# A change to a kernel

A Trainium2 kernel in Tile for eight cores. Each change is traced through the code before it is run; then its result is given, and at the end why.

## The inputs

From the reference program:

~~~python
D_MODEL = 1024
BATCH = 1
SEQ = 512
DEPTH = 1
SSM_HEADS = 16
SSM_HEAD_DIM = 64
SSM_D_INNER = SSM_HEADS * SSM_HEAD_DIM
SSM_GROUPS = 2
SSM_STATE = 128
SSM_CONV_DIM = SSM_D_INNER + 2 * SSM_GROUPS * SSM_STATE
GDN_HEADS = 8
GDN_HEAD_K = 128
GDN_HEAD_V = 128
GDN_K_DIM = GDN_HEADS * GDN_HEAD_K
GDN_V_DIM = GDN_HEADS * GDN_HEAD_V
GDN_QKV_DIM = 2 * GDN_K_DIM + GDN_V_DIM
CONV_K = 4
CHUNK = 64
FFN_HIDDEN = -(-8 * D_MODEL // (3 * 256)) * 256
EPS = 1e-6
IN_SPLIT_SIZES = (SSM_D_INNER, SSM_CONV_DIM, SSM_HEADS,
                  GDN_QKV_DIM, GDN_V_DIM, GDN_HEADS, GDN_HEADS,
                  D_MODEL, D_MODEL)
IN_DIM = sum(IN_SPLIT_SIZES)
IN_SPLIT_IDX = tuple(int(i) for i in np.cumsum(IN_SPLIT_SIZES)[:-1])
kernel_name = "hybrid_ssd_gdn_gated_merge_block"
_first_inputs = setup_float32
_narrow_inputs = setup_float32
~~~

The reference program's inputs, by name, type and shape, before any split over the cores:

~~~text
x: bfloat16 [1, 512, 1024]
norm_mix_w: bfloat16 [1, 1024]
w_in: bfloat16 [1, 1024, 8736]
ssm_conv_w: bfloat16 [1, 4, 1536]
ssm_conv_b: bfloat16 [1, 1536]
ssm_dt_bias: bfloat16 [1, 16]
ssm_a_log: bfloat16 [1, 16]
ssm_d: bfloat16 [1, 16]
ssm_norm_w: bfloat16 [1, 1024]
gdn_conv_w: bfloat16 [1, 4, 3072]
gdn_a_log: bfloat16 [1, 8]
gdn_dt_bias: bfloat16 [1, 8]
gdn_norm_w: bfloat16 [1, 128]
w_proj_ssm: bfloat16 [1, 1024, 1024]
w_proj_gdn: bfloat16 [1, 1024, 1024]
w_out: bfloat16 [1, 1024, 1024]
norm_ffn_w: bfloat16 [1, 1024]
w_ffn_in: bfloat16 [1, 1024, 5632]
w_ffn_down: bfloat16 [1, 2816, 1024]
final_norm_w: bfloat16 [1024]
~~~

## The kernel

This version passes the check below. Parts that the changes do not touch are left out, as marked.

~~~python
from concourse import mybir, bass
from concourse.alu_op_type import AluOpType as A
from concourse.replica_groups import PhysicalAddress, get_dma_mask_from_physical, logical_to_physical_core_id
F = mybir.ActivationFunctionType
BF = mybir.dt.bfloat16
F32 = mybir.dt.float32
SYNC = mybir.DependencyInfo(mybir.DependencyClass.Sync, mybir.DependencyReason.DATA)
NOSYNC = mybir.DependencyInfo(mybir.DependencyClass.NoSync, mybir.DependencyReason.SCHED_ONLY)
C_ZS, C_XS, C_B, C_C, C_DT = 0, 1024, 2048, 2304, 2560
C_Q, C_K, C_V = 2576, 3600, 4624
C_ZG, C_A, C_BETA = 5648, 6672, 6680
C_GS, C_GG = 6688, 7712
# ... lines 13 to 22 left out
def kernel(tc, ins, outs):
    nc = tc.nc
    V, S, PE, G = nc.vector, nc.scalar, nc.tensor, nc.gpsimd
# ... lines 26 to 28 left out
    def nosync(after, before):
        tc.add_manual_dep(after.ins, before.ins.name, NOSYNC, reason="act table phase")
    with tc.sbuf_pool(name="sb", bufs=1) as sb, tc.psum_pool(name="ps", bufs=1) as ps:
        _n = [0]
        def T(shape, dt=BF, name=None, tag=None, bufs=1):
            _n[0] += 1
            if tag:
                return sb.tile(shape, dt, name=name or f"t{_n[0]}", tag=tag, bufs=bufs)
            return sb.tile(shape, dt, name=name or f"t{_n[0]}")
        def TB(shape, dt=BF, name=None):
            return T(shape, dt, name, tag="two_k", bufs=24)
        def TT(shape=(128, 512), dt=BF):
            return T(list(shape), dt, tag="tmp", bufs=5)
        def P(tag, shape, dt=F32, bufs=2):
            _n[0] += 1
            return ps.tile(shape, dt, name=f"p{_n[0]}", tag=tag, bufs=bufs)
        gsR, ggR = T([128, 8, 64], name="gsR"), T([128, 8, 64], name="ggR")
# ... lines 46 to 51 left out
        with tc.collective(replica_groups=[list(range(8))], shared_outs=shared, sems=11) as cc:
            def a2a(dst, src, sem):
                inc = cc.remote_dma_broadcast_einops(dst[:], src[:], remote_sem=cc.sems[sem], rearrange="R p S f -> S p R f")
                cc.wait_inc(cc.sems[sem], inc, acquire=[dst[:]])
            def ag(dst, src, sem, pat):
                inc = cc.remote_dma_broadcast_einops(dst[:], src[:], remote_sem=cc.sems[sem], repeat=pat)
                cc.wait_inc(cc.sems[sem], inc, acquire=[dst[:]])
            ident = T([128, 128], name="ident")
            ones = T([128, 128], name="ones")
# ... lines 61 to 63 left out
            epsc = T([128, 2], F32, name="epsc")
# ... lines 65 to 68 left out
            xt = [TB([128, 1024], name=f"x{c}") for c in range(4)]
# ... lines 70 to 80 left out
            wab = T([128, 8, 4], name="wab")
# ... lines 82 to 86 left out
            alog = T([128, 3], name="alog")
# ... lines 88 to 94 left out
            srow = T([5, 3, 128], name="srow")
# ... lines 96 to 100 left out
            wload("B", grp * 128 + C_B)
            wload("C", grp * 128 + C_C)
            wload("zs", pid * 128 + C_ZS)
            wload("zg", pid * 128 + C_ZG)
            lrow = T([17, 128], name="lrow")
            nc.sync.dma_start(out=lrow[0:8], in_=ins["norm_ffn_w"][0].rearrange("(k p) -> k p", p=128))
            nc.sync.dma_start(out=lrow[8:16], in_=ins["ssm_norm_w"][0].rearrange("(k p) -> k p", p=128))
            nc.sync.dma_start(out=lrow[16:17], in_=ins["gdn_norm_w"][:, :])
            wload("gs", pid * 128 + C_GS)
            nc.sync.dma_start(out=dcol[0:64, :], in_=ins["ssm_d"][:, 0:1].to_broadcast([64, 1]))
            nc.sync.dma_start(out=dcol[64:128, :], in_=ins["ssm_d"][:, 1:2].to_broadcast([64, 1]))
            wload("gg", pid * 128 + C_GG)
            xo = TB([128, 1024], name="xo")
            nc.sync.dma_start(out=xo[0:64], in_=ins["x"][0, bass.ds(pid * 64, 64), :])
            fwb = T([128, 512], name="fwb")
            for h in range(2):
                nc.sync.dma_start(out=fwb[h * 64:(h + 1) * 64, :],
                                  in_=ins["final_norm_w"][h * 512:(h + 1) * 512].unsqueeze(0).to_broadcast([64, 512]))
            bulk = []
            def bload(**kw):
# ... lines 121 to 123 left out
                bulk.append(d)
                return d
            wps, wpg, wo = (T([128, 8, 1024], name=n) for n in ("wps", "wpg", "wo"))
            for t, key in ((wps, "w_proj_ssm"), (wpg, "w_proj_gdn"), (wo, "w_out")):
                src = ins[key][0].rearrange("(k p) c -> p k c", p=128)
                for k in range(8):
                    bload(out=t[:, k], in_=src[:, k])
# ... lines 131 to 136 left out
            G.affine_select(out=tri[:], in_=ones[:], pattern=[[1, 128]], compare_op=A.is_ge, fill=0.0,
                            base=0, channel_multiplier=-1)
            neg = T([128, 128], name="neg")
            V.memset(neg[:], 0.0)
            G.affine_select(out=neg[:], in_=neg[:], pattern=[[1, 128]], compare_op=A.is_ge, fill=-1e30,
                            base=0, channel_multiplier=-1)
            lmask = []
            for l in range(7):
                b = 1 << l
                m = T([128, 128], name=f"lm{l}")
                mv = m[:].rearrange("p (n h r) -> p n h r", h=2, r=b)
                V.memset(m[:], 0.0)
                V.memset(mv[:, :, 1, :], -1.0)
                nb = 128 // (2 * b)
                G.affine_select(out=m[:], in_=m[:], pattern=[[-2 * b, nb], [0, 2 * b]], compare_op=A.is_ge, fill=0.0,
                                base=0, channel_multiplier=1)
                G.affine_select(out=m[:], in_=m[:], pattern=[[2 * b, nb], [0, 2 * b]], compare_op=A.is_ge, fill=0.0,
                                base=b - 1, channel_multiplier=-1)
                lmask.append(m)
            Pb, M = [None], [None]
            for l in range(1, 7):
                MP = TB([128, 2, 4, 128], name=f"MP{l}")
                G.memset(MP[:, 1], 0.0)
                Pb.append(MP[:, 1])
                M.append(MP[:, 0])
            ub = [T([128, 515], name=f"u{i}") for i in range(2)]
# ... lines 163 to 371 stand in the diff
            V.tensor_tensor(Ut, M[0][:], b4(ident), op=A.add)
# ... lines 373 to 440 stand in the diff
                b = 1 << l
                for hf in range(2):
                    hs = slice(hf * 2, hf * 2 + 2)
                    pp = P(TAG[hf], [128, 2, 64])
                    for c in range(2):
# ... lines 446 to 452 stand in the diff
                    for c in range(2):
                        cg = hf * 2 + c
                        if l < 6:
                            rhs = Pb[l][:, cg].rearrange("p (n h r) -> p n h r", h=2, r=b)[:, :, 0, :]
                            PE.matmul(ptu[:, 0, c], lhsT=Ut[:, cg], rhs=rhs, start=True, stop=True)
                    for c in range(2):
                        cg = hf * 2 + c
                        rhs = Ut[:, cg].rearrange("p (n h r) -> p n h r", h=2, r=b)[:, :, 1, :]
                        PE.matmul(ptu[:, 1, c], lhsT=Pb[l][:, cg], rhs=rhs, start=True, stop=True)
                    if l < 6:
                        tv = ev(Tt[:, hs], b, 0)
# ... lines 464 to 490 stand in the diff
            Mh, Cg = [], []
            for h in range(2):
                m = T([128, 4, 128], name=f"Mh{h}")
# ... lines 494 to 513 stand in the diff
                    o = py[h * 64:(h + 1) * 64, c, :]
                    PE.matmul(o, lhsT=xdt[:, c, h, :], rhs=Mh[h][:, c, :], start=True, stop=(c == 0))
                    if c:
                        PE.matmul(o, lhsT=Sm[c][:, h, :], rhs=Cg[h][:, c * 128:(c + 1) * 128], start=False, stop=True)
# ... lines 518 to 575 stand in the diff
            def lact(*a, **kw):
                i = S.activation(*a, **kw)
                nosync(i, pl)
                return i
            lno = T([128, 512], F32, tag="f2k", bufs=2)
            lact(lno[:], pn[:], F.Ln, scale=1.0 / 128, bias=epsc[:, 1:2])
# ... lines 582 to 599 stand in the diff
            xoT = T([128, 8, 64], name="xoT")
            V.tensor_copy(xoT[:], pxo[:])
            sq = TT((128, 8, 64))
            V.tensor_tensor(sq[:], ysR[:], ysR[:], op=A.mult)
            psn = P("ms", [128, 2, 64])
            for g in range(2):
                for r in range(4):
                    PE.matmul(psn[:, g, :], lhsT=ones[:], rhs=sq[:, g * 4 + r, :], start=(r == 0), stop=(r == 3))
            lns = T([128, 2, 64], F32)
            i_ = S.activation(lns[:], psn[:], F.Ln, scale=1.0 / 512, bias=epsc[:, 0:1])
            nosync(i_, pl)
            rs = T([128, 2, 64])
            S.activation(rs[:], lns[:], F.Exp, scale=-0.5)
            ysw = TT((128, 8, 64))
            sn0 = 46
            V.tensor_tensor(ysw[:], ysR[:], cols[:, sn0:sn0 + 8].unsqueeze(2).to_broadcast([128, 8, 64]), op=A.mult)
            ysn = T([128, 2, 4, 64])
            V.tensor_tensor(ysn[:], ysw[:].rearrange("p (g r) f -> p g r f", g=2),
                            rs[:].unsqueeze(2).to_broadcast([128, 2, 4, 64]), op=A.mult)
            def tproj(wt, rhs, hf, tag):
                pm = P(tag, [128, 4, 64])
                for m in range(4):
                    for k in range(8):
                        mm = hf * 4 + m
                        PE.matmul(pm[:, m, :], lhsT=wt[:, k, mm * 128:(mm + 1) * 128], rhs=rhs(k), start=(k == 0), stop=(k == 7))
                return pm
            wd = [[None] * 8 for _ in range(3)]
            dsrc = ins["w_ffn_down"][0].rearrange("(r h) c -> h r c", h=352)
            def wdload(i, gate=None):
                t, r = i // 8, i % 8
                wd[t][r] = TB([128, 1024], name=f"wd{t}_{r}")
                d = bload(out=wd[t][r][0:HS[t]], in_=dsrc[t * 128:t * 128 + HS[t], r])
                if gate is not None:
# ... lines 633 to 635 left out
            m1, m2, mg = TT((128, 8, 64)), TT((128, 8, 64)), T([128, 8, 64], name="mg")
            for hf in range(2):
                hs = slice(hf * 4, hf * 4 + 4)
                pS_ = tproj(wps, lambda k: ysn[:, k // 4, k % 4, :], hf, "mm")
                V.tensor_tensor(m1[:, hs], pS_[:], gsR[:, hs], op=A.mult)
            for hf in range(2):
                hs = slice(hf * 4, hf * 4 + 4)
                pG_ = tproj(wpg, lambda k: ygR[:, k, :], hf, "mm")
                V.tensor_tensor(m2[:, hs], pG_[:], ggR[:, hs], op=A.mult)
                V.tensor_tensor(mg[:, hs], m1[:, hs], m2[:, hs], op=A.add)
            x2b = [T([128, 4, 64], name=f"x2b{i}") for i in range(2)]
            sq2 = TT((128, 8, 64))
            for hf in range(2):
                pm = P("cA" if hf == 0 else "cB", [128, 4, 64])
                for k0 in (0, 4):
                    for m in range(4):
                        mm = hf * 4 + m
                        for k in range(k0, k0 + 4):
                            PE.matmul(pm[:, m, :], lhsT=wo[:, k, mm * 128:(mm + 1) * 128], rhs=mg[:, k, :],
                                      start=(k == 0 and m == 0), stop=(k == 7), skip_group_check=True)
                V.tensor_tensor(x2b[hf][:], pm[:], xoT[:, hf * 4:hf * 4 + 4, :], op=A.add)
                V.tensor_tensor(sq2[:, hf * 4:hf * 4 + 4, :], x2b[hf][:], x2b[hf][:], op=A.mult)
                ag((x2A, x2B)[hf], x2b[hf], 4 + hf, "R p k f -> S p k R f")
            pr2 = P("ms", [128, 64])
# ... lines 660 to 674 left out
            for t in range(3):
                n = HS[t]
                pgu = []
                for gu in range(2):
                    pm = P("mm" if gu == 0 else "ms", [128, 512])
# ... lines 680 to 688 left out
                sg = TT()
# ... lines 690 to 699 left out
            for hf in range(2):
                o = pd[hf * 64:(hf + 1) * 64]
                for m in range(4):
                    PE.matmul(o[:, m * 128:(m + 1) * 128], lhsT=x2b[hf][:, m, :], rhs=ident[:], start=(m == 0), stop=False,
                              skip_group_check=True)
# ... lines 705 to 741 left out
~~~

## The check

Each version is built for the chip and then run in the instruction-level simulator with its race detector on. The run must end, and the outputs must be finite and agree with the reference within bounds. A version can fail by a data race, a semaphore race, a deadlock, NaN or inf, wrong values, a read of memory that it has not written, or a refusal by the build. The simulator fills memory that was never written with NaN and refuses most reads of bytes that still belong to an earlier tile. Tile gives a tile its slot at its first write; tiles of one tag take their slots in the order in which the code first writes them, while other ready work may be reordered; a deadlock over slots is found when the kernel is built.

## Change 1, to the kernel above

~~~diff
--- before.py
+++ after.py
@@ -163,209 +163,203 @@
             for t in ub:
                 V.memset(t[:, 0:3], 0.0)
             S.preload_act_table_set("natural_log_exp_and_others")
-            with tc.manual_schedule(engines={mybir.EngineType.PE, mybir.EngineType.DVE, mybir.EngineType.Activation}):
+            def nv(i):
+                return i.rearrange("p a b -> p (a b)")
+            ss = T([128, 5], F32, name="ss")
+            lnr, rst = T([128, 4], F32), T([128, 4], F32)
+            junkA, junkV = TB([128, 1024]), TB([128, 1024])
+            dr = [T([128, 128], name=f"dr{c}") for c in range(4)]
+            cols = T([128, 64], F32, name="cols")
+            hT = T([128, 8, 512], name="hT")
+            CW = {"q": 8, "k": 12, "v": 16, "xs": 20, "B": 26, "C": 32}
+            diag = {}
+            def mkdiag(nm, eng):
+                diag[nm] = T([128, 4, 128], name="dg_" + nm)
+                for j in range(4):
+                    cw = cols[:, CW[nm] + j:CW[nm] + j + 1]
+                    if eng is V:
+                        V.tensor_scalar(diag[nm][:, j, :], in0=ident[:], scalar1=cw, scalar2=None, op0=A.mult)
+                    else:
+                        G.tensor_scalar(diag[nm][:, j, :], in0=ident[:], scalar1=cw, scalar2=1.0, op0=A.mult, op1=A.mult)
+            def sqA(src, o):
+                S.activation(junkA[:, 0:src.shape[1]], src, F.Square, accum_out=o)
+            def sqV(src, o):
+                V.scalar_tensor_tensor(junkV[:, 0:src.shape[1]], in0=src, scalar=1.0, in1=src, op0=A.mult, op1=A.mult, accum_out=o)
+            def rscale(c):
+                S.activation(lnr[:, c:c + 1], ss[:, c:c + 1], F.Ln, scale=1.0 / 1024, bias=epsc[:, 0:1])
+                S.activation(rst[:, c:c + 1], lnr[:, c:c + 1], F.Exp, scale=-0.5)
+                V.tensor_scalar(dr[c][:], in0=ident[:], scalar1=rst[:, c:c + 1], scalar2=None, op0=A.mult)
+            def proj1(pm, nm, k):
+                PE.matmul(pm[:], lhsT=w[nm][:, k, :], rhs=hT[:, k, :], start=(k == 0), stop=(k == 7))
+            ENG = mybir.EngineType
+            with tc.manual_schedule(engines={ENG.PE, ENG.DVE, ENG.Activation}):
                 pwm = P("mm", [128, 512])
-                for i in range(10):
+                for i in range(12):
                     PE.matmul(pwm[:], lhsT=xt[0][:, 0:128], rhs=xt[0][:, 0:512], start=True, stop=True)
-                ss = T([128, 5], F32, name="ss")
-                lnr, rst = T([128, 4], F32), T([128, 4], F32)
-                junkA, junkV = TB([128, 1024]), TB([128, 1024])
-                def sqA(src, o):
-                    S.activation(junkA[:, 0:src.shape[1]], src, F.Square, accum_out=o)
-                def sqV(src, o):
-                    V.scalar_tensor_tensor(junkV[:, 0:src.shape[1]], in0=src, scalar=1.0, in1=src, op0=A.mult, op1=A.mult, accum_out=o)
-                dr = [T([128, 128], name=f"dr{c}") for c in range(4)]
-                def rscale(c):
-                    S.activation(lnr[:, c:c + 1], ss[:, c:c + 1], F.Ln, scale=1.0 / 1024, bias=epsc[:, 0:1])
-                    S.activation(rst[:, c:c + 1], lnr[:, c:c + 1], F.Exp, scale=-0.5)
-                    V.tensor_scalar(dr[c][:], in0=ident[:], scalar1=rst[:, c:c + 1], scalar2=None, op0=A.mult)
                 sqA(xt[0][:], ss[:, 0:1])
                 sqV(xt[1][:], ss[:, 1:2])
                 rscale(0)
                 sqA(xt[2][:], ss[:, 2:3])
                 rscale(1)
-                sqA(xt[3][:, 0:512], ss[:, 3:4])
-                sqV(xt[3][:, 512:1024], ss[:, 4:5])
+                sqV(xt[3][:, 0:512], ss[:, 3:4])
+                sqA(xt[3][:, 512:1024], ss[:, 4:5])
                 V.tensor_tensor(ss[:, 3:4], ss[:, 3:4], ss[:, 4:5], op=A.add)
                 rscale(2)
                 rscale(3)
                 pc = P("ms", [128, 64], BF)
-                cols = T([128, 64], F32, name="cols")
                 PE.transpose(pc[:, 0:8], nrow[:], ident[0:8, 0:8])
                 for b in range(3):
                     PE.transpose(pc[:, 8 + 4 * b:12 + 4 * b], grow[:, b, :], ident[0:4, 0:4])
                 V.tensor_copy(cols[:, 0:20], pc[:, 0:20])
-                CW = {"q": 8, "k": 12, "v": 16, "xs": 20, "B": 26, "C": 32}
-                diag = {}
-                def mkdiag(nm, eng):
-                    diag[nm] = T([128, 4, 128], name="dg_" + nm)
-                    for j in range(4):
-                        cw = cols[:, CW[nm] + j:CW[nm] + j + 1]
-                        if eng is V:
-                            V.tensor_scalar(diag[nm][:, j, :], in0=ident[:], scalar1=cw, scalar2=None, op0=A.mult)
-                        else:
-                            G.tensor_scalar(diag[nm][:, j, :], in0=ident[:], scalar1=cw, scalar2=1.0, op0=A.mult, op1=A.mult)
-                hT = T([128, 8, 512], name="hT")
                 pab = P("cA", [128, 4, 4])
+                pmk = P("mm", [128, 512])
+                def hproj(k):
+                    proj1(pmk, "k", k)
+                    for c in range(4):
+                        PE.matmul(pab[:, c, :], lhsT=hT[:, k, c * 128:(c + 1) * 128], rhs=wab[:, k, :],
+                                  start=(k == 0 and c == 0), stop=(k == 7), skip_group_check=True)
                 for k in range(8):
-                    pt = P("mm" if k % 2 else "ms", [128, 4, 128])
+                    pt = P("cB" if k % 2 else "ms", [128, 4, 128])
                     for c in range(4):
                         PE.matmul(pt[:, c, :], lhsT=xt[c][:, k * 128:(k + 1) * 128], rhs=dr[c][:], start=True, stop=True)
                     if k % 2:
-                        S.activation(hT[:, k, :], pt[:].rearrange("p a b -> p (a b)"), F.Copy, scale=cols[:, k:k + 1])
+                        S.activation(hT[:, k, :], nv(pt[:]), F.Copy, scale=cols[:, k:k + 1])
                     else:
-                        V.tensor_scalar(hT[:, k, :], in0=pt[:].rearrange("p a b -> p (a b)"), scalar1=cols[:, k:k + 1],
-                                        scalar2=None, op0=A.mult)
+                        V.tensor_scalar(hT[:, k, :], in0=nv(pt[:]), scalar1=cols[:, k:k + 1], scalar2=None, op0=A.mult)
+                    if k >= 3:
+                        hproj(k - 3)
+                for k in (5, 6, 7):
+                    hproj(k)
                 mkdiag("k", V)
-            for k in range(8):
-                for c in range(4):
-                    PE.matmul(pab[:, c, :], lhsT=hT[:, k, c * 128:(c + 1) * 128], rhs=wab[:, k, :],
-                              start=(k == 0 and c == 0), stop=(k == 7), skip_group_check=True)
-            def proj_half(pm, nm, k0, n=4):
-                for k in range(k0, k0 + n):
-                    PE.matmul(pm[:], lhsT=w[nm][:, k, :], rhs=hT[:, k, :], start=(k == 0), stop=(k == 7))
-            pmk = P("mm", [128, 512])
-            proj_half(pmk, "k", 0, 8)
+            man = tc.manual_schedule(engines={ENG.PE})
+            man.__enter__()
+            fillq = []
+            def fill(n=1):
+                for _ in range(n):
+                    if fillq:
+                        fillq.pop(0)()
+            st = {}
+            def f_proj(nm, post):
+                def f(k):
+                    if k == 0:
+                        st[nm] = P("mm", [128, 512])
+                    proj1(st[nm], nm, k)
+                    if k == 7 and post is not None:
+                        post(st[nm])
+                return [lambda k=k: f(k) for k in range(8)]
+            def f_conv(i, nm, post):
+                def f(j):
+                    if j == 0:
+                        st["c" + nm] = P("ms", [128, 512])
+                    PE.matmul(st["c" + nm][:], lhsT=diag[nm][:, j, :], rhs=ub[i][:, j:j + 512], start=(j == 0), stop=(j == 3))
+                    if j == 3:
+                        post(st["c" + nm])
+                return [lambda j=j: f(j) for j in range(4)]
+            def ucopy(i, pm, eng):
+                (S.copy if eng is S else V.tensor_copy)(ub[i][:, 3:515], pm[:])
             u4 = T([128, 4, 4], F32)
             V.tensor_tensor(u4[:, :, 0:3], pab[:, :, 0:3], bias4[:].unsqueeze(1).to_broadcast([128, 4, 3]), op=A.add)
             V.tensor_scalar(u4[:, :, 3], in0=pab[:, :, 3], scalar1=-1.0, scalar2=None, op0=A.mult)
+            ucopy(0, pmk, V)
             ab3, en3, l3, sp3 = (T([128, 4, 4], F32) for _ in range(4))
             ea = T([128, 3], F32)
             S.activation(ab3[:], u4[:], F.Abs)
             S.activation(en3[:], ab3[:], F.Exp, scale=-1.0)
             last_ln = S.activation(l3[:], en3[:], F.Ln, bias=1.0)
-            V.scalar_tensor_tensor(sp3[:], in0=u4[:], scalar=0.0, in1=l3[:], op0=A.max, op1=A.add)
-            gv = T([128, 3, 4], F32, name="gv")
-            ea_i = S.activation(ea[:], alog[:], F.Exp)
-            nosync(ea_i, last_ln)
-            V.scalar_tensor_tensor(gv[:], in0=sp3[:, :, 0:3].rearrange("p c h -> p h c"), scalar=-1.0,
-                                   in1=ea[:].unsqueeze(2).to_broadcast([128, 3, 4]), op0=A.mult, op1=A.mult)
-            ghi, glo = T([128, 3, 4]), T([128, 3, 4])
-            V.tensor_copy(ghi[:], gv[:])
-            V.tensor_tensor(glo[:], gv[:], ghi[:], op=A.subtract)
             pxt = S.preload_act_table_set("exp_and_others")
-            nosync(pxt, ea_i)
+            nosync(pxt, last_ln)
             explist = []
             def xact(*a, **kw):
                 i = S.activation(*a, **kw)
                 nosync(i, pxt)
                 explist.append(i)
                 return i
+            xact(ea[:], alog[:], F.Exp)
+            V.scalar_tensor_tensor(sp3[:], in0=u4[:], scalar=0.0, in1=l3[:], op0=A.max, op1=A.add)
+            gv = T([128, 3, 4], F32, name="gv")
+            V.scalar_tensor_tensor(gv[:], in0=sp3[:, :, 0:3].rearrange("p c h -> p h c"), scalar=-1.0,
+                                   in1=ea[:].unsqueeze(2).to_broadcast([128, 3, 4]), op0=A.mult, op1=A.mult)
+            ghi, glo = T([128, 3, 4]), T([128, 3, 4])
+            V.tensor_copy(ghi[:], gv[:])
+            V.tensor_tensor(glo[:], gv[:], ghi[:], op=A.subtract)
             beta = T([128, 4], F32)
             xact(beta[:], sp3[:, :, 3], F.Exp, scale=-1.0)
-            def ucopy(i, pm, eng):
-                if eng is S:
-                    S.copy(ub[i][:, 3:515], pm[:])
-                else:
-                    V.tensor_copy(ub[i][:, 3:515], pm[:])
-            def conv(i, nm):
-                pcv = P("mm", [128, 512])
-                for j in range(4):
-                    PE.matmul(pcv[:], lhsT=diag[nm][:, j, :], rhs=ub[i][:, j:j + 512], start=(j == 0), stop=(j == 3))
-                return pcv
-            ucopy(0, pmk, V)
-            pmq = P("mm", [128, 512])
-            proj_half(pmq, "q", 0, 8)
+            qf = f_proj("q", lambda pm: ucopy(1, pm, V))
+            for f in qf[0:4]:
+                f()
+            KQ = T([128, 2, 512], name="KQ")
+            def tsilu(dst, pcv):
+                th = T([128, 512], F32, tag="f2k", bufs=2)
+                xact(th[:], pcv[:], F.Tanh, scale=0.5)
+                V.scalar_tensor_tensor(dst, in0=th[:], scalar=1.0, in1=pcv[:], op0=A.add, op1=A.mult)
+            for f in f_conv(0, "k", lambda pcv: tsilu(KQ[:, 0, :], pcv)):
+                f()
             mkdiag("q", V)
+            for f in qf[4:8]:
+                f()
             pg = P("cB", [128, 2, 12])
             for i, m in enumerate((tri, ones)):
-                PE.matmul(pg[:, i, :], lhsT=m[:], rhs=ghi[:].rearrange("p a b -> p (a b)"), start=True, stop=False)
-                PE.matmul(pg[:, i, :], lhsT=m[:], rhs=glo[:].rearrange("p a b -> p (a b)"), start=False, stop=True)
-            cc3 = T([128, 3, 12], F32, name="cc3")
-            V.tensor_copy(cc3[:, 0, :], pg[:, 0, :])
-            V.tensor_copy(cc3[:, 2, :], pg[:, 1, :])
-            ngc = T([128, 12], F32)
-            V.tensor_scalar(ngc[:], in0=cc3[:, 0, :], scalar1=-1.0, scalar2=None, op0=A.mult)
-            V.tensor_tensor(cc3[:, 1, :], cc3[:, 2, :], cc3[:, 0, :], op=A.subtract)
-            EG, E = [None] * 3, [None] * 3
-            def eg_mm(h, tag):
+                PE.matmul(pg[:, i, :], lhsT=m[:], rhs=nv(ghi[:]), start=True, stop=False)
+                PE.matmul(pg[:, i, :], lhsT=m[:], rhs=nv(glo[:]), start=False, stop=True)
+            EG, E = [None] * 2, [None] * 3
+            def rows(h, tag):
                 pr = P(tag, [128, 4, 128])
                 for c in range(4):
                     PE.matmul(pr[:, c, :], lhsT=ghi[:, h, c:c + 1].to_broadcast([128, 128]), rhs=tri[:], start=(c == 0), stop=False,
                               skip_group_check=True)
                     PE.matmul(pr[:, c, :], lhsT=glo[:, h, c:c + 1].to_broadcast([128, 128]), rhs=tri[:], start=False, stop=True,
                               skip_group_check=True)
-                EG[h] = T([128, 512], name=f"EG{h}")
-                xact(EG[h][:], pr[:].rearrange("p a b -> p (a b)"), F.Exp)
                 return pr
-            def e_mm(h, pr):
+            def decay(h, pr):
                 PE.matmul(pr[:], lhsT=ident[:], rhs=neg[:].unsqueeze(1).to_broadcast([128, 4, 128]), start=False, stop=True,
                           skip_group_check=True)
                 E[h] = T([128, 4, 128], name=f"E{h}")
                 for c in range(4):
                     xact(E[h][:, c, :], pr[:, c, :], F.Exp, bias=ngc[:, h * 4 + c:h * 4 + c + 1])
-            pr2 = eg_mm(2, "cA")
-            KQ = T([128, 2, 512], name="KQ")
-            def tsilu(dst, pcv):
-                th = T([128, 512], F32, tag="f2k", bufs=2)
-                xact(th[:], pcv[:], F.Tanh, scale=0.5)
-                V.scalar_tensor_tensor(dst, in0=th[:], scalar=1.0, in1=pcv[:], op0=A.add, op1=A.mult)
-            pck = conv(0, "k")
-            e_mm(2, pr2)
-            tsilu(KQ[:, 0, :], pck)
-            ucopy(1, pmq, V)
-            ex3 = T([128, 3, 12], F32, name="ex3")
-            xact(ex3[:], cc3[:], F.Exp)
-            sqk = TT()
-            V.tensor_tensor(sqk[:], KQ[:, 0, :], KQ[:, 0, :], op=A.mult)
-            fillq = []
-            def fill(n=1):
-                for _ in range(n):
-                    if fillq:
-                        fillq.pop(0)()
-            st = {}
+            cc3 = T([128, 3, 12], F32, name="cc3")
+            ngc = T([128, 12], F32)
+            V.tensor_scalar(ngc[:], in0=pg[:, 0, :], scalar1=-1.0, scalar2=None, op0=A.mult)
+            V.tensor_copy(cc3[:, 0, :], pg[:, 0, :])
+            V.tensor_copy(cc3[:, 2, :], pg[:, 1, :])
+            V.tensor_tensor(cc3[:, 1, :], cc3[:, 2, :], cc3[:, 0, :], op=A.subtract)
+            pr2 = rows(2, "cA")
+            decay(2, pr2)
             silus = []
             pls = [None]
             def silu(o, i, **kw):
-                if pls[0] is None:
-                    pls[0] = S.preload_act_table_set("silu_and_others")
-                    for a in explist:
-                        nosync(pls[0], a)
                 a = S.activation(o, i, F.Silu, **kw)
                 nosync(a, pls[0])
                 silus.append(a)
                 return a
-            def f_proj(nm, post, n=4):
-                def first():
-                    st[nm] = P("mm", [128, 512])
-                    proj_half(st[nm], nm, 0, n)
-                fillq.append(first)
-                for k in range(n, 8, n):
-                    def f(k=k):
-                        proj_half(st[nm], nm, k, n)
-                        if k + n == 8:
-                            post(st[nm])
-                    fillq.append(f)
-            def f_conv(i, nm, post):
-                def f():
-                    post(conv(i, nm))
-                fillq.append(f)
-            def f_do(fn):
-                fillq.append(fn)
             vT, BT, CT, xsT = (T([128, 512], name=n) for n in ("vT", "BT", "CT", "xsT"))
             zg, zs = T([128, 512], name="zg"), T([128, 512], name="zs")
-            pss = P("ms", [128, 4])
-            pcq = conv(1, "q")
+            Bf = f_proj("B", lambda pm: ucopy(0, pm, S))
+            for f in Bf[0:3]:
+                f()
+            for f in f_conv(1, "q", lambda pcv: tsilu(KQ[:, 1, :], pcv)):
+                f()
+            sqk = TT()
+            V.tensor_tensor(sqk[:], KQ[:, 0, :], KQ[:, 0, :], op=A.mult)
+            AKk, AKq = T([128, 4, 128], name="AKk"), T([128, 4, 128], name="AKq")
+            pss = P("cB", [128, 4])
             for c in range(4):
                 PE.matmul(pss[:, c:c + 1], lhsT=sqk[:, c * 128:(c + 1) * 128], rhs=ones[:, 0:1], start=True, stop=True)
+            pk = P("cB", [128, 4, 128])
+            for c in range(4):
+                s_ = slice(c * 128, (c + 1) * 128)
+                PE.matmul(pk[:, c], lhsT=KQ[:, 0, s_], rhs=KQ[:, 0, s_], start=True, stop=True)
+            ex3 = T([128, 3, 12], F32, name="ex3")
+            xact(ex3[:], cc3[:], F.Exp)
             sse, rec, Dc, sqs = (T([128, 4], F32) for _ in range(4))
             V.tensor_scalar(sse[:], in0=pss[:], scalar1=4.0 * EPS, scalar2=None, op0=A.add)
             V.reciprocal(rec[:], sse[:])
             V.tensor_tensor(Dc[:], rec[:], beta[:], op=A.mult)
             G.tensor_tensor(sqs[:], sse[:], half[:], op=A.pow)
-            AKk, AKq = T([128, 4, 128], name="AKk"), T([128, 4, 128], name="AKq")
-            M[0] = TT((128, 4, 128))
-            for hf in range(2):
-                pk = P("cA" if hf == 0 else "cB", [128, 2, 128])
-                for c in range(2):
-                    s = slice((hf * 2 + c) * 128, (hf * 2 + c + 1) * 128)
-                    PE.matmul(pk[:, c], lhsT=KQ[:, 0, s], rhs=KQ[:, 0, s], start=True, stop=True)
-                for c in range(2):
-                    cg = hf * 2 + c
-                    V.scalar_tensor_tensor(AKk[:, cg], in0=pk[:, c], scalar=Dc[:, cg:cg + 1], in1=E[2][:, cg], op0=A.mult, op1=A.mult)
-            tsilu(KQ[:, 1, :], pcq)
+            for c in range(4):
+                V.scalar_tensor_tensor(AKk[:, c], in0=pk[:, c], scalar=Dc[:, c:c + 1], in1=E[2][:, c], op0=A.mult, op1=A.mult)
             def b4(t):
                 return t[:].unsqueeze(1).to_broadcast([128, 4, 128])
+            M[0] = TT((128, 4, 128))
             V.tensor_tensor(M[0][:], AKk[:], b4(lmask[0]), op=A.mult)
             UT = TB([128, 2, 4, 128], name="UT")
             Ut, Tt = UT[:, 0], UT[:, 1]
@@ -373,68 +367,68 @@
             V.tensor_tensor(M[1], AKk[:], b4(lmask[1]), op=A.mult)
             for l in range(2, 7):
                 (V if l < 4 else G).tensor_tensor(M[l], AKk[:], b4(lmask[l]), op=A.mult)
-            pq = P("ms", [128, 4, 128])
-            for c in range(4):
-                s = slice(c * 128, (c + 1) * 128)
-                PE.matmul(pq[:, c], lhsT=KQ[:, 0, s], rhs=KQ[:, 1, s], start=True, stop=True)
-            for c in range(4):
-                V.scalar_tensor_tensor(AKq[:, c], in0=pq[:, c], scalar=Dc[:, c:c + 1], in1=E[2][:, c], op0=A.mult, op1=A.mult)
+            for f in Bf[3:8]:
+                f()
+            def egs(h, tag):
+                pr = rows(h, tag)
+                EG[h] = T([128, 512], name=f"EG{h}")
+                xact(EG[h][:], nv(pr[:]), F.Exp)
+                return pr
+            pr0, pr1 = egs(0, "cA"), egs(1, "ms")
+            decay(0, pr0)
+            decay(1, pr1)
+            pls[0] = S.preload_act_table_set("silu_and_others")
+            for a in explist:
+                nosync(pls[0], a)
+            p2 = P("ms", [128, 64], BF)
+            for b in range(3):
+                PE.transpose(p2[:, 6 * b:6 * b + 5], srow[:, b, :], ident[0:5, 0:5])
+            PE.transpose(p2[:, 18:35], lrow[:], ident[0:17, 0:17])
+            V.tensor_copy(cols[:, 20:55], p2[:, 0:35])
+            for nm in ("B", "C", "v", "xs"):
+                mkdiag(nm, V)
             VK = T([128, 4, 2, 128], name="VK")
-            kd = T([128, 4, 128], name="kd")
+            kd, qn = T([128, 4, 128], name="kd"), T([128, 4, 128], name="qn")
             nege, kds = T([128, 4], F32), T([128, 4], F32)
             V.tensor_scalar(nege[:], in0=ex3[:, 0, 8:12], scalar1=-1.0, scalar2=None, op0=A.mult)
             V.tensor_tensor(kds[:], ex3[:, 1, 8:12], Dc[:], op=A.mult)
-            pkn = P("ms", [128, 4, 128], BF)
-            for c in range(4):
-                PE.transpose(pkn[:, c, :], KQ[:, 0, c * 128:(c + 1) * 128], ident[:])
-            for c in range(4):
-                V.tensor_scalar(VK[:, c, 1, :], in0=pkn[:, c, :], scalar1=nege[:, c:c + 1], scalar2=None, op0=A.mult)
-                S.activation(kd[:, c, :], pkn[:, c, :], F.Copy, scale=kds[:, c:c + 1])
-            qg = T([128, 512], name="qg")
-            G.tensor_tensor(qg[:], KQ[:, 1, :], EG[2][:], op=A.mult)
+            dgq = T([128, 4, 128], name="dgq")
+            for c in (1, 2, 3):
+                G.tensor_scalar(dgq[:, c], in0=ident[:], scalar1=ex3[:, 0, 8 + c:9 + c], scalar2=1.0, op0=A.mult, op1=A.mult)
             qsq = T([128, 512], name="qsq")
-            S.activation(qsq[:], KQ[:, 1, :], F.Square, scale=0.064)
-            def cols2():
-                p2 = P("ms", [128, 64], BF)
-                for b in range(3):
-                    PE.transpose(p2[:, 6 * b:6 * b + 5], srow[:, b, :], ident[0:5, 0:5])
-                PE.transpose(p2[:, 18:35], lrow[:], ident[0:17, 0:17])
-                V.tensor_copy(cols[:, 20:55], p2[:, 0:35])
-                for nm in ("B", "C", "xs", "v"):
-                    mkdiag(nm, V)
-            f_proj("B", lambda pm: ucopy(0, pm, S))
-            f_do(cols2)
-            prs = {}
-            f_do(lambda: prs.__setitem__(0, eg_mm(0, "ms")))
-            f_do(lambda: e_mm(0, prs[0]))
-            f_proj("C", lambda pm: ucopy(1, pm, V))
-            f_conv(0, "B", lambda pcv: silu(BT[:], pcv[:], bias=cols[:, 30:31]))
-            f_do(lambda: prs.__setitem__(1, eg_mm(1, "ms")))
-            f_do(lambda: e_mm(1, prs[1]))
-            f_proj("xs", lambda pm: ucopy(0, pm, V))
-            f_conv(1, "C", lambda pcv: silu(CT[:], pcv[:], bias=cols[:, 36:37]))
-            f_proj("v", lambda pm: ucopy(1, pm, S))
-            f_conv(0, "xs", lambda pcv: silu(xsT[:], pcv[:], bias=cols[:, 24:25]))
-            f_conv(1, "v", lambda pcv: silu(vT[:], pcv[:]))
-            f_proj("zs", lambda pm: silu(zs[:], pm[:]))
+            G.tensor_tensor(qsq[:], KQ[:, 1, :], KQ[:, 1, :], op=A.mult)
+            fillq += f_proj("C", lambda pm: ucopy(1, pm, V))
+            fillq += f_conv(0, "B", lambda pcv: silu(BT[:], pcv[:], bias=cols[:, 30:31]))
+            vf = f_proj("v", lambda pm: ucopy(0, pm, S))
+            fillq += vf[0:4]
+            fillq += f_conv(1, "C", lambda pcv: silu(CT[:], pcv[:], bias=cols[:, 36:37]))
+            fillq += vf[4:8]
+            xf = f_proj("xs", lambda pm: ucopy(1, pm, V))
+            fillq += xf[0:4]
+            fillq += f_conv(0, "v", lambda pcv: silu(vT[:], pcv[:]))
+            fillq += xf[4:8]
+            zf = f_proj("zs", lambda pm: silu(zs[:], pm[:]))
+            fillq += zf[0:4]
+            fillq += f_conv(1, "xs", lambda pcv: silu(xsT[:], pcv[:], bias=cols[:, 24:25]))
+            fillq += zf[4:8]
             def zgpost(pm):
                 silu(zg[:], pm[:])
                 G.tensor_scalar(zg[:], in0=zg[:], scalar1=cols[:, 54:55], scalar2=1.0, op0=A.mult, op1=A.mult)
-            def gpost(pm, nm, dst, sem):
-                th = T([128, 512], F32, tag="f2k", bufs=2)
-                t_ = S.activation(th[:], pm[:], F.Tanh, scale=0.5)
-                nosync(t_, pls[0])
-                silus.append(t_)
-                sg = T([128, 8, 64], name="sg_" + nm)
-                G.tensor_scalar(sg[:].rearrange("p a b -> p (a b)"), in0=th[:], scalar1=0.5, scalar2=0.5, op0=A.mult, op1=A.add)
-                a2a(dst, sg, sem)
+            fillq += f_proj("zg", zgpost)
             TAG = ("cA", "cB")
+            fill(2)
             for hf in range(2):
                 pt = P(TAG[hf], [128, 2, 128])
                 for c in range(2):
                     PE.matmul(pt[:, c], lhsT=Ut[:, hf * 2 + c], rhs=ident[:], start=True, stop=True)
                 S.copy(Tt[:, hf * 2:hf * 2 + 2], pt[:])
-            fill(1)
+            pkn = P("ms", [128, 4, 128], BF)
+            for c in range(4):
+                PE.transpose(pkn[:, c, :], KQ[:, 0, c * 128:(c + 1) * 128], ident[:])
+            for c in range(4):
+                V.tensor_scalar(VK[:, c, 1, :], in0=pkn[:, c, :], scalar1=nege[:, c:c + 1], scalar2=None, op0=A.mult)
+                S.activation(kd[:, c, :], pkn[:, c, :], F.Copy, scale=kds[:, c:c + 1])
+            fill(2)
             def ev(ap3, b, odd):
                 return ap3.rearrange("p c (n h r) -> p c n h r", h=2, r=b)[:, :, :, odd, :]
             for l in range(1, 7):
@@ -446,7 +440,7 @@
                         rhs = Tt[:, hf * 2 + c].rearrange("p (n h r) -> p n h r", h=2, r=b)[:, :, 0, :]
                         PE.matmul(pp[:, c], lhsT=M[l][:, hf * 2 + c], rhs=rhs, start=True, stop=True)
                     S.copy(ev(Pb[l][:, hs], b, 0), pp[:].rearrange("p c (n r) -> p c n r", r=b))
-                fill(2 if l % 2 else 1)
+                fill(3 if l % 2 else 2)
                 for hf in range(2):
                     hs = slice(hf * 2, hf * 2 + 2)
                     ptu = P(TAG[hf], [128, 2, 2, 64])
@@ -464,27 +458,39 @@
                         V.tensor_tensor(tv, ptu[:, 0].rearrange("p c (n r) -> p c n r", r=b), tv, op=A.add)
                     uv = ev(Ut[:, hs], b, 1)
                     V.tensor_tensor(uv, ptu[:, 1].rearrange("p c (n r) -> p c n r", r=b), uv, op=A.add)
-                fill(2)
-            pvn = P("cB", [128, 4, 128], BF)
+                if l == 2:
+                    pq = P("ms", [128, 4, 128])
+                    for c in range(4):
+                        s_ = slice(c * 128, (c + 1) * 128)
+                        PE.matmul(pq[:, c], lhsT=KQ[:, 0, s_], rhs=KQ[:, 1, s_], start=True, stop=True)
+                    for c in range(4):
+                        V.scalar_tensor_tensor(AKq[:, c], in0=pq[:, c], scalar=Dc[:, c:c + 1], in1=E[2][:, c], op0=A.mult, op1=A.mult)
+                if l == 3:
+                    pqn = P("ms", [128, 4, 128], BF)
+                    for c in (1, 2, 3):
+                        PE.transpose(pqn[:, c, :], KQ[:, 1, c * 128:(c + 1) * 128], ident[:])
+                    S.copy(qn[:, 1:4], pqn[:, 1:4])
+                fill(3 if l % 2 else 2)
+            pvn = P("ms", [128, 4, 128], BF)
             for c in range(4):
                 PE.transpose(pvn[:, c, :], vT[:, c * 128:(c + 1) * 128], ident[:])
             for c in range(4):
                 V.tensor_scalar(VK[:, c, 0, :], in0=pvn[:, c, :], scalar1=sqs[:, c:c + 1], scalar2=None, op0=A.mult)
-            while fillq:
-                fill(1)
             pbn = P("ms", [128, 4, 128], BF)
             for c in range(4):
                 PE.transpose(pbn[:, c, :], BT[:, c * 128:(c + 1) * 128], ident[:])
             Bn = T([128, 4, 128], name="Bn")
-            pxn = P("ms", [128, 4, 2, 64], BF)
-            for c in range(4):
-                PE.transpose(pxn[:, c].rearrange("p a b -> p (a b)"), xsT[:, c * 128:(c + 1) * 128], ident[:])
-            last_bn = S.copy(Bn[:], pbn[:])
-            xdt, xdec = T([128, 4, 2, 64], name="xdt"), T([128, 4, 2, 64], name="xdec")
-            last_sb = V.tensor_tensor(xdt[:], pxn[:], sp3[:, :, 0:2].unsqueeze(3).to_broadcast([128, 4, 2, 64]), op=A.mult)
-            fill(1)
-            G.tensor_tensor(xdec[:], xdt[:], ex3[:, 1, 0:8].rearrange("p (h c) -> p c h", h=2).unsqueeze(3).to_broadcast([128, 4, 2, 64]),
-                            op=A.mult)
+            S.copy(Bn[:], pbn[:])
+            fill(3)
+            XW = T([128, 4, 2, 128], name="XW")
+            for hf in range(2):
+                px = P(TAG[hf], [128, 2, 2, 128])
+                for c in range(2):
+                    PE.matmul(px[:, c], lhsT=Ut[:, hf * 2 + c], rhs=VK[:, hf * 2 + c], start=True, stop=True)
+                if hf == 0:
+                    S.copy(XW[:, 0:2], px[:])
+                else:
+                    V.tensor_copy(XW[:, 2:4], px[:])
             pcb = P("ms", [128, 4, 128])
             for c in range(4):
                 PE.matmul(pcb[:, c, :], lhsT=BT[:, c * 128:(c + 1) * 128], rhs=CT[:, c * 128:(c + 1) * 128], start=True, stop=True)
@@ -494,20 +500,66 @@
                 V.tensor_tensor(m[:], pcb[:], E[h][:], op=A.mult)
                 Mh.append(m)
                 cg = T([128, 512], name=f"Cg{h}")
-                cgi = G.tensor_tensor(cg[:], CT[:], EG[h][:], op=A.mult)
+                G.tensor_tensor(cg[:], CT[:], EG[h][:], op=A.mult)
                 Cg.append(cg)
+            fill(3)
+            Sg = [None] + [T([128, 128], name=f"Sg{c}") for c in range(1, 4)]
+            Ph = T([128, 2, 128], name="Ph")
+            pS = P("cA", [128, 128])
+            pPh = P("cB", [128, 2, 128])
+            PE.matmul(pS[:], lhsT=kd[:, 0], rhs=XW[:, 0, 0], start=True, stop=True)
+            for c in (1, 2):
+                PE.matmul(pPh[:, c - 1], lhsT=XW[:, c, 1], rhs=kd[:, c], start=True, stop=True)
+            S.copy(Sg[1][:], pS[:])
+            for c in (1, 2):
+                V.scalar_tensor_tensor(Ph[:, c - 1], in0=ident[:], scalar=ex3[:, 2, 8 + c:9 + c], in1=pPh[:, c - 1],
+                                       op0=A.mult, op1=A.add)
+            pZ = P("cB", [128, 3, 128])
+            for c in (1, 2, 3):
+                PE.matmul(pZ[:, c - 1], lhsT=XW[:, c, 1], rhs=AKq[:, c], start=True, stop=False)
+                PE.matmul(pZ[:, c - 1], lhsT=qn[:, c], rhs=dgq[:, c], start=False, stop=True)
+            Z = T([128, 3, 128], name="Z")
+            S.copy(Z[:], pZ[:])
+            fill(2)
+            for c in (1, 2):
+                pS_ = P("cA", [128, 128])
+                PE.matmul(pS_[:], lhsT=kd[:, c], rhs=XW[:, c, 0], start=True, stop=False)
+                PE.matmul(pS_[:], lhsT=Ph[:, c - 1], rhs=Sg[c][:], start=False, stop=True)
+                S.copy(Sg[c + 1][:], pS_[:])
+                fill(2)
+            pxn = P("ms", [128, 4, 2, 64], BF)
+            for c in range(4):
+                PE.transpose(nv(pxn[:, c]), xsT[:, c * 128:(c + 1) * 128], ident[:])
+            xdt, xdec = T([128, 4, 2, 64], name="xdt"), T([128, 4, 2, 64], name="xdec")
+            last_sb = V.tensor_tensor(xdt[:], pxn[:], sp3[:, :, 0:2].unsqueeze(3).to_broadcast([128, 4, 2, 64]), op=A.mult)
+            last_pool = G.tensor_tensor(xdec[:], xdt[:], ex3[:, 1, 0:8].rearrange("p (h c) -> p c h", h=2).unsqueeze(3).to_broadcast([128, 4, 2, 64]),
+                            op=A.mult)
+            po = P("cB", [128, 4, 128])
+            for c in range(4):
+                PE.matmul(po[:, c, :], lhsT=XW[:, c, 0], rhs=AKq[:, c], start=True, stop=(c == 0))
+                if c:
+                    PE.matmul(po[:, c, :], lhsT=Sg[c][:], rhs=Z[:, c - 1], start=False, stop=True)
+            osq = TT()
+            S.activation(osq[:], nv(po[:]), F.Square, scale=0.5)
             pst = P("ms", [128, 3, 128])
             for c in range(3):
-                PE.matmul(pst[:, c, :], lhsT=Bn[:, c, :], rhs=xdec[:, c].rearrange("p a b -> p (a b)"), start=True, stop=True)
-            fill(1)
+                PE.matmul(pst[:, c, :], lhsT=Bn[:, c, :], rhs=nv(xdec[:, c]), start=True, stop=True)
             Sm = [None] * 4
             Sm[1] = T([128, 2, 64], name="Sm1")
-            S.copy(Sm[1][:].rearrange("p a b -> p (a b)"), pst[:, 0, :])
+            S.copy(nv(Sm[1][:]), pst[:, 0, :])
             for c in (1, 2):
                 Sm[c + 1] = T([128, 2, 64], name=f"Sm{c + 1}")
                 for h in range(2):
                     V.scalar_tensor_tensor(Sm[c + 1][:, h, :], in0=Sm[c][:, h, :], scalar=ex3[:, 2, h * 4 + c:h * 4 + c + 1],
                                            in1=pst[:, c, h * 64:(h + 1) * 64], op0=A.mult, op1=A.add)
+            pn = P("cA", [128, 512])
+            sd128 = T([128, 128], name="sd128")
+            V.tensor_scalar(sd128[:], in0=ones[:], scalar1=0.064 * 0.064, scalar2=None, op0=A.mult)
+            PE.matmul(pn[:], lhsT=sd128[:], rhs=qsq[:], start=True, stop=False)
+            fill(2)
+            PE.matmul(pn[:], lhsT=ones[:], rhs=osq[:], start=False, stop=True)
+            while fillq:
+                fill(1)
             py = P("ms", [128, 4, 128])
             for c in range(4):
                 for h in range(2):
@@ -518,58 +570,10 @@
             ysum = TT()
             dcf = T([128, 1], F32)
             nosync(V.tensor_copy(dcf[:], dcol[:]), last_sb)
-            V.scalar_tensor_tensor(ysum[:], in0=xsT[:], scalar=dcf[:], in1=py[:].rearrange("p a b -> p (a b)"), op0=A.mult, op1=A.add)
+            V.scalar_tensor_tensor(ysum[:], in0=xsT[:], scalar=dcf[:], in1=nv(py[:]), op0=A.mult, op1=A.add)
             ys = T([128, 8, 64], name="ys")
-            V.tensor_tensor(ys[:].rearrange("p a b -> p (a b)"), ysum[:], zs[:], op=A.mult)
+            V.tensor_tensor(nv(ys[:]), ysum[:], zs[:], op=A.mult)
             a2a(ysR, ys, 0)
-            f_proj("zg", zgpost)
-            f_proj("gs", lambda pm: gpost(pm, "gs", gsR, 1))
-            f_proj("gg", lambda pm: gpost(pm, "gg", ggR, 2))
-            XW = T([128, 4, 2, 128], name="XW")
-            for hf in range(2):
-                px = P(TAG[1 - hf], [128, 2, 2, 128])
-                for c in range(2):
-                    PE.matmul(px[:, c], lhsT=Ut[:, hf * 2 + c], rhs=VK[:, hf * 2 + c], start=True, stop=True)
-                if hf == 0:
-                    S.copy(XW[:, 0:2], px[:])
-                else:
-                    V.tensor_copy(XW[:, 2:4], px[:])
-            fill(1)
-            Sg = [None] + [T([128, 128], name=f"Sg{c}") for c in range(1, 4)]
-            Ph = T([128, 2, 128], name="Ph")
-            pS = P("cA", [128, 3, 128])
-            pPh = P("cB", [128, 2, 128])
-            PE.matmul(pS[:, 0], lhsT=kd[:, 0], rhs=XW[:, 0, 0], start=True, stop=True)
-            for c in (1, 2):
-                PE.matmul(pPh[:, c - 1], lhsT=XW[:, c, 1], rhs=kd[:, c], start=True, stop=True)
-            S.copy(Sg[1][:], pS[:, 0])
-            for c in (1, 2):
-                V.scalar_tensor_tensor(Ph[:, c - 1], in0=ident[:], scalar=ex3[:, 2, 8 + c:9 + c], in1=pPh[:, c - 1],
-                                       op0=A.mult, op1=A.add)
-            pZ = P("cB", [128, 3, 128])
-            for c in (1, 2, 3):
-                PE.matmul(pZ[:, c - 1], lhsT=XW[:, c, 1], rhs=AKq[:, c], start=True, stop=True)
-            Z = T([128, 3, 128], name="Z")
-            V.tensor_tensor(Z[:], pZ[:], qg[:, 128:512].rearrange("p (a b) -> p a b", a=3), op=A.add)
-            fill(1)
-            for c in (1, 2):
-                pS_ = P("cA", [128, 128])
-                PE.matmul(pS_[:], lhsT=kd[:, c], rhs=XW[:, c, 0], start=True, stop=False)
-                PE.matmul(pS_[:], lhsT=Ph[:, c - 1], rhs=Sg[c][:], start=False, stop=True)
-                S.copy(Sg[c + 1][:], pS_[:])
-                fill(1)
-            po = P("cB", [128, 4, 128])
-            for c in range(4):
-                PE.matmul(po[:, c, :], lhsT=XW[:, c, 0], rhs=AKq[:, c], start=True, stop=(c == 0))
-                if c:
-                    PE.matmul(po[:, c, :], lhsT=Sg[c][:], rhs=Z[:, c - 1], start=False, stop=True)
-            osq = TT()
-            S.activation(osq[:], po[:].rearrange("p a b -> p (a b)"), F.Square, scale=0.5)
-            pn = P("cA", [128, 512])
-            PE.matmul(pn[:], lhsT=ones[:], rhs=qsq[:], start=True, stop=False)
-            PE.matmul(pn[:], lhsT=ones[:], rhs=osq[:], start=False, stop=True)
-            while fillq:
-                fill(1)
             pl = S.preload_act_table_set("natural_log_exp_and_others")
             for a in silus:
                 nosync(pl, a)
@@ -582,18 +586,30 @@
             Rg = T([128, 512], name="Rg")
             lact(Rg[:], lno[:], F.Exp, scale=-0.5)
             yt = TT()
-            V.scalar_tensor_tensor(yt[:], in0=po[:].rearrange("p a b -> p (a b)"), scalar=0.5, in1=Rg[:], op0=A.mult, op1=A.mult)
+            V.scalar_tensor_tensor(yt[:], in0=nv(po[:]), scalar=0.5, in1=Rg[:], op0=A.mult, op1=A.mult)
             yg = T([128, 8, 64], name="yg")
-            V.tensor_tensor(yg[:].rearrange("p a b -> p (a b)"), yt[:], zg[:], op=A.mult)
+            V.tensor_tensor(nv(yg[:]), yt[:], zg[:], op=A.mult)
             a2a(ygR, yg, 3)
             pair = T([128, 128], F32, name="pair")
             nosync(V.tensor_copy(pair[:], ident[:]), last_sb)
             V.tensor_copy(pair[0:64, 64:128], ident[0:64, 0:64])
             V.tensor_copy(pair[64:128, 0:64], ident[64:128, 64:128])
+            gl = None
+            for nm, dst, sem in (("gs", gsR, 1), ("gg", ggR, 2)):
+                for f in f_proj(nm, None):
+                    f()
+                e1 = T([128, 512], F32, tag="f2k", bufs=2)
+                V.tensor_scalar(e1[:], in0=st[nm][:], scalar1=-80.0, scalar2=None, op0=A.max)
+                lact(e1[:], e1[:], F.Exp, scale=-1.0)
+                lact(e1[:], e1[:], F.Ln, bias=1.0)
+                sg = T([128, 8, 64], name="sg_" + nm)
+                lact(nv(sg[:]), e1[:], F.Exp, scale=-1.0)
+                a2a(dst, sg, sem)
+            man.__exit__(None, None, None)
             for k in range(8):
                 wi = G.tensor_scalar(wf[:, k].rearrange("p a b -> p (a b)"), in0=wf[:, k].rearrange("p a b -> p (a b)"),
                                 scalar1=cols[:, 38 + k:39 + k], scalar2=1.0, op0=A.mult, op1=A.mult)
-                nosync(wi, cgi)
+                nosync(wi, last_pool)
             pxo = P("ms", [128, 8, 64], BF)
             for k in range(8):
                 PE.transpose(pxo[:, k, :], xo[0:64, k * 128:(k + 1) * 128], ident[0:64, 0:64])
~~~

### Trace

1. The hunks, in order.
   - Hunk 1: helpers (`mkdiag`, `sqA`, `sqV`, `rscale`) move above the manual block, where `nv` and `proj1` are new. The k projection and `pab` are interleaved with the `hT` transposes (tags cB/ms for `pt`, mm for `pmk`, cA for `pab`). A second manual schedule, PE only, opens. Projections and convolutions become one-matmul fill entries on mm and ms. The ACT table order changes, `EG[2]` is dropped, and `pss`/`pk` go to cB.
   - Hunk 2: `egs`, `decay` and the `cols` tail move before the fill queue. `qn` and `dgq` replace `qg`. `qsq` becomes a GpSimd square. The `fillq` order changes.
   - Hunks 3 and 4: fill counts; `pq` and `pqn` sit inside the level loop; `pvn` uses ms.
   - Hunks 5 and 6: the gdn tail moves ahead of the ssm output; `sd128` is new; `pn` is split by fills.
   - Hunk 7: the gates gs and gg become exp/ln/exp after `pl`; the manual schedule exits; `wi` follows `last_pool`.

2. The prologue. `if k >= 3: hproj(k - 3)` gives hproj(0) at k=3 and hproj(4) at k=7, then 5, 6, 7, so all eight run and each reads an `hT[:, k]` evacuated earlier in code order. Does `pab` lose sums? Only k=0, c=0 has start=True. By the Trainium skill's PSUM page that clears the bank's bits, so the other columns overwrite at k=0 and add later. `pmk` lies in another tile and bank. mm holds `pwm` and `pmk`, which are two slots, and `pwm` has no later access. `pt` cycles cB and ms, each freed by a V or S evacuation. Closed.

3. Is any ACT/DVE cycle made by moving the x3 halves? ACT order: square0, ln/exp 0, square2, ln/exp 1, square of the x3 upper half, ln/exp 2 and 3. DVE order: square1, dr0, dr1, x3 lower half, add, dr2, dr3. Every cross wait points to something earlier on the other queue. `ss[:,3]` and `ss[:,4]` are both written before the add. No cycle.

4. The `ub` buffers. Sequence on `ub[0]`: k copy, conv k, B copy (post of `Bf[7]`), conv B, v copy, conv v. On `ub[1]`: q copy (`qf[7]`), conv q, C copy, conv C, xs copy, conv xs. In the queue, conv B (entries 8-11) precedes v's copy (23), conv C (16-19) precedes xs's copy (35), conv v is 28-31, and conv xs is 40-43. Each conv reads the projection it names. The diagonals exist first: k in the prologue, q before `f_conv(1, "q")`, the rest after `cols[:, 20:55]` and before the first `fill`.

5. Is a result consumed before its fill has run? The queue holds 56 entries: C 0-7, conv B 8-11, v 12-15, conv C 16-19, v 20-23, xs 24-27, conv v 28-31, xs 32-35, zs 36-39, conv xs 40-43, zs 44-47, zg 48-55. Consumption: 2+2, then 6,4,6,4,6,4 for l=1..6, leaving 34 done at `pvn`. Conv v ended at 31, so `vT` exists. `BT` (11) precedes `pbn`, and `CT` (19) precedes `pcb`. Then fill(3), fill(3), fill(2) reach 42, the `Sg` loop's two fill(2) reach 46, and `pxn` needs `xsT` (43): met. fill(2) and the drain finish zs and zg before `py`, `ysum` and `yt`. Closed by the counts.

6. With PE in strict order, can a half-finished conv hold an ms slot that a later tile needs? The tight place is l=3: entries 14-16 open conv C, then `pqn` is written, then 17-19 close it. The ms sequence is `pkn`, conv B, `pq`, conv C, `pqn`: conv C and `pqn` fill two slots, and `pq` is released by the V reads of `AKq`, which need only `Dc`, `E[2]` and `pq`. At entries 40-41 conv xs is open, but no ms tile is written until 43 is done. Conv v runs 28-29 at the end of l=5 and 30-31 in l=6, with no ms tile between. No deadlock, even with alternating slots.

7. The other tags. cB: `pg` is read by three V instructions, then `pss`, `pk`, the level tiles, `px`, `pPh`, `pZ`, `po`; each predecessor two back has readers independent of later PE work. cA: `pab`, `pr2`, `pr0`, the level tiles, `px`, `pS`, two `pS_`, `pn`. `pn` stays live over the fills, which use mm only (46-55). The tmp order is `sqk`, `M[0]`, `osq`, `ysum`, `yt`, which are five slots. f2k takes two `th`, `lno` and two `e1`; each successor waits for finished readers.

8. The ACT table edges. `nosync(pxt, last_ln)` puts the exp table after the last Ln, and `xact` entries follow `pxt`. `pls[0]` is made after `decay(1, pr1)`, with every `xact` already in `explist`. The first `silu` comes from a fill afterwards, so `pls[0]` is not None. `pl` follows `silus`, all appended by the drain. The edges and the PE order agree; no cycle.

9. The numbers of `Z`. Formerly `qg` was q[d,t]·exp(g[t]) added to `pZ`. Now lhsT=`qn[:, c]` is [t,d] and rhs=`dgq[:, c]` is diag of `ex3[:, 0, 8+c]`, giving [d,t] with the same factor; 8+c is h=2 in the h*4+c layout. `qn` and `dgq` are written for c=1,2,3 and read for exactly those. Each `pZ` column group starts and adds before the next start clears the bits, so nothing is overwritten. Closed.

10. `qsq` is the plain square and `sd128` is 0.064 squared, so the sum equals the former one up to bf16 rounding of the constant, about 0.2 percent at most. The accumulation starts with `sd128` and adds `ones`·`osq` in the same bank; both writes are PE in order. `osq` reads a complete `po`.

11. The gates. exp(-ln(1+exp(-x))) is the sigmoid that 0.5·tanh(x/2)+0.5 gave. `max` with -80 bounds exp at about 5.5e34, finite in fp32. Ln and Exp are under `pl`'s set, which the skill's ScalarE page says holds both. `e1` is written by V from PSUM first, one PSUM input. The sends keep sems 1 and 2, and `a2a` follows the write of `sg`.

12. Legality and space. Added GpSimd operands (`dgq`, `qsq`) are SBUF. `S.copy` of the bf16 `pqn` writes SBUF. `p2` leaves columns 5, 11 and 17 unnamed; the PSUM page says an odd 2-byte transpose zeroes the half-word after it, so these are written. Space: `qg` and `EG2` leave (2 KiB), `qn` and `dgq` come (2 KiB), `sd128` adds 256 bytes. The total cannot be formed. `last_bn` and `cgi` vanish; no printed line still reads either.

13. Weighing. The riskiest new access is the write of `pqn` while conv C is open under fixed PE order; the two-slot sequence in step 6 closes it, and the fill counts in step 5 close the reads of `vT` and `xsT`. Nothing printed fails, so a pass is forecast, with residual risk in slot behaviour and unseen lines.

Verdict before the run: it passes the check (chance of passing: 83 in 100).

### Result

The version passed the check.

## Why change 1 passed

A near version produced NaN or inf:

~~~text
concourse.bass_interp.WorkerFailure: Worker process crashed during simulation: 1 (exit code 1), 2 (exit code 1), 3 (exit code 1), 4 (exit code 1), 5 (exit code 1), 6 (exit code 1), 7 (exit code 1), 8 (exit code 1)
Worker 1 raised bass_rust.NonfiniteError: p198_911 has 65536 nan elements, 100%
(The other workers' errors are in this exception's `raised`, and on stderr.)
~~~

From that version to this one:

~~~diff
--- before.py
+++ after.py
@@ -521,11 +521,4 @@
             Z = T([128, 3, 128], name="Z")
             S.copy(Z[:], pZ[:])
-            pxn = P("ms", [128, 4, 2, 64], BF)
-            for c in range(4):
-                PE.transpose(nv(pxn[:, c]), xsT[:, c * 128:(c + 1) * 128], ident[:])
-            xdt, xdec = T([128, 4, 2, 64], name="xdt"), T([128, 4, 2, 64], name="xdec")
-            last_sb = V.tensor_tensor(xdt[:], pxn[:], sp3[:, :, 0:2].unsqueeze(3).to_broadcast([128, 4, 2, 64]), op=A.mult)
-            last_pool = G.tensor_tensor(xdec[:], xdt[:], ex3[:, 1, 0:8].rearrange("p (h c) -> p c h", h=2).unsqueeze(3).to_broadcast([128, 4, 2, 64]),
-                            op=A.mult)
             fill(2)
             for c in (1, 2):
@@ -535,4 +528,11 @@
                 S.copy(Sg[c + 1][:], pS_[:])
                 fill(2)
+            pxn = P("ms", [128, 4, 2, 64], BF)
+            for c in range(4):
+                PE.transpose(nv(pxn[:, c]), xsT[:, c * 128:(c + 1) * 128], ident[:])
+            xdt, xdec = T([128, 4, 2, 64], name="xdt"), T([128, 4, 2, 64], name="xdec")
+            last_sb = V.tensor_tensor(xdt[:], pxn[:], sp3[:, :, 0:2].unsqueeze(3).to_broadcast([128, 4, 2, 64]), op=A.mult)
+            last_pool = G.tensor_tensor(xdec[:], xdt[:], ex3[:, 1, 0:8].rearrange("p (h c) -> p c h", h=2).unsqueeze(3).to_broadcast([128, 4, 2, 64]),
+                            op=A.mult)
             po = P("cB", [128, 4, 128])
             for c in range(4):
~~~

The place that the near version broke is the transpose that reads `xsT` into `pxn`. `xsT` is written only by the last entry of `f_conv(1, "xs", ...)`, and that entry runs only when `fill` pops it. Code order decides what a read sees.

The fill queue numbers conv xs 40 to 43. Pops: `fill(2)` twice gives 4, the six levels give 6, 4, 6, 4, 6, 4, so 34 are done at `pvn`. Two `fill(3)` give 40, the `fill(2)` after `S.copy(Z[:], pZ[:])` gives 42, and the two in the `Sg` loop give 46. `pxn` stands after that loop, so entry 43 has run and `silu(xsT[:], ...)` precedes the read.

In the near version the `pxn` block stood before that `fill(2)`, with 40 entries done (0 to 39). No conv xs matmul had been issued, so `xsT` had no writer. The check's rule that unwritten memory holds NaN then gives a NaN transpose. The message names `p198_911` with 65536 elements, all NaN; `pxn` is 128 x 4 x 2 x 64 = 65536. The message does not print the tag, and other PSUM tiles have that size too. But only this block moved, and of the tiles it reads from outside (`xsT`, `ident`, `sp3`, `ex3`) only `xsT` had no writer before it. The order of the pops comes from the code, the NaN fill from the check.

On a chip. No chip run of this version is shown, and a pass in the simulator leaves that open.

The trace in hindsight. The forecast was right. Step 5 decided it: its counts of 34, 42 and 46 stand on recount, and "`pxn` needs `xsT` (43): met" is the very read that the near version got wrong. Step 6 also holds: entries 40 and 41 open conv xs, and the next ms tile, `pxn`, comes after 43. No step's conclusion is false here. Step 6 is loose in one place: of "entries 14-16" only 16 belongs to conv C, since by step 5's list 14 and 15 are v's. The pass settles for the simulator the open doubts on slots (steps 6 and 7), the act table edges (step 8) and the space total that step 12 could not form. Step 12 rested on left-out lines for that total.

To carry over. When work is popped from a fill queue, count the pops up to each consumer of a queued result, and recount when a consumer or a `fill` moves: here a move past 6 pops separated NaN from a written `xsT`.
